# A change to a kernel

A Trainium2 kernel in Tile for eight cores. Each change is traced through the code before it is run; then its result is given, and at the end why.

## The inputs

From the reference program:

~~~python
D_MODEL = 1024
BATCH = 1
SEQ = 512
DEPTH = 1
D_SC = 512
SC_KERNEL = 3
D_POOL = 512
POOL_WINDOWS = (2, 4, 8, 16)
N_POOL_GROUPS = 4
POOL_GROUP = D_POOL // N_POOL_GROUPS
POOL_OUT_GROUP = D_MODEL // N_POOL_GROUPS
D_CONF = 512
CONF_KERNEL = 31
N_DIFF_HEADS = 4
DIFF_HEAD_DIM = 64
D_DIFF_QK = N_DIFF_HEADS * 2 * DIFF_HEAD_DIM
D_DIFF_V = N_DIFF_HEADS * 2 * DIFF_HEAD_DIM
Q_BLOCK = 128
N_BRANCHES = 4
N_IN = 3 * D_SC + D_POOL + 2 * D_CONF + 2 * D_DIFF_QK + D_DIFF_V + N_BRANCHES * D_MODEL
D_FF = 2816
FFN_KERNEL = 3
EPS = 1e-6
kernel_name = "hybrid_parallel_gated_mixers"
_first_inputs = setup_float32
_narrow_inputs = setup_float32
~~~

## The kernel

This version passes the check below.

~~~python
import numpy as np
from concourse import bass, mybir
BF = mybir.dt.bfloat16
FP16 = mybir.dt.float16
F32 = mybir.dt.float32
ALL = ("core_a", "core_b", "hbm")
Q4 = ("core_a", "core_b")
GROUP = [list(range(8))]
ACT = mybir.ActivationFunctionType
OP = mybir.AluOpType
EPS = 1e-6
NEG = -1e30
HALO = 32
OWN = 256
LOC = HALO + OWN
S = 512
def input_shard_spec():
    return {
        "sc_conv": (None, None, Q4),
        "sc_out": (None, None, Q4),
        "pool_w": (None, Q4, None, None),
        "pool_scale": (None, Q4),
        "conf_conv": (None, None, Q4),
        "conf_conv_b": (None, Q4),
        "conf_ln_g": (None, Q4),
        "conf_ln_b": (None, Q4),
        "conf_out": (None, None, Q4),
        "diff_out": (None, None, Q4),
        "ffn_down": (None, ALL, None),
    }
def _bf16(a):
    import ml_dtypes
    return np.ascontiguousarray(a.astype(ml_dtypes.bfloat16))
def _masks():
    out = np.zeros((2, 128, 896), np.float32)
    for h in range(2):
        row0 = h * 256 + np.arange(128)[:, None]
        out[h, :, 0:384] = np.where(np.arange(384)[None] <= row0, 0.0, -NEG)
        out[h, :, 384:896] = np.where(np.arange(512)[None] <= row0 + 128, 0.0, -NEG)
    return out
def _halo():
    out = np.ones((2, 96, 1), np.float32)
    out[0, 0:HALO] = 0.0
    return out
def _bands():
    out = np.zeros((8, 128, 512), np.float32)
    s = np.arange(128)[:, None]
    t = np.arange(128)[None, :]
    for g, w in enumerate((2, 4, 8, 16)):
        inside = (s <= t) & (s > t - w)
        edge = inside / np.minimum(t + 1, w) - (s == t)
        inner = inside / w - (s == t)
        before = (s - 128 > t - w) / w
        for h in range(2):
            o = out[2 * g + h]
            o[:, 0:128] = inner if h else edge
            o[:, 128:256] = inner
            o[:, 256:384] = before
            if h:
                o[0:HALO, 384:512] = before[128 - HALO:]
    return out
def kernel(tc, ins, outs):
    nc = tc.nc
    pid = nc.partition_id()
    q4 = nc.snap(pid // 2)
    half = nc.snap(pid % 2)
    E = mybir.EngineType
    with tc.sbuf_pool(name="sb", bufs=1) as pool, tc.psum_pool(name="ps", bufs=7) as psum:
        with tc.manual_schedule(engines={E.PE, E.DVE, E.Activation, E.Pool, E.SP}):
            _body(tc, nc, pool, psum, ins, outs, pid, q4, half)
def _body(tc, nc, pool, psum, ins, outs, pid, q4, half):
    def sb(shape, name, dt=BF, tag=None):
        return pool.tile(shape, dt, name=name, tag=tag or name)
    def ps():
        return psum.tile([128, 512], F32, name="ps", tag="ps")
    def psb(dt=BF):
        return psum.tile([128, 1024], dt, name="psb", tag="ps")
    mm, tr = nc.tensor.matmul, nc.tensor.transpose
    V, A, P = nc.vector, nc.scalar, nc.gpsimd
    AX = mybir.AxisListType.X
    I32 = mybir.dt.int32
    ident_d = nc.inline_tensor(_bf16(np.eye(128)), name="ident_c")
    masks_d = nc.inline_tensor(_bf16(_masks()), name="masks_c")
    bands_d = nc.inline_tensor(_bf16(_bands()), name="bands_c")
    halo_d = nc.inline_tensor(_halo(), name="halo_c")
    xw = sb([96, 3, 1024], "xw")
    ident = sb([128, 128], "ident")
    hm = sb([96, 1], "hm", F32)
    ones_bf = sb([128, 512], "ones_bf")
    V.memset(ones_bf[:, 0:128], 1.0)
    V.memset(ones_bf[:, 128:], 1.0)
    junk = sb([128, 1024], "junk")
    xin = ins["x"][0]
    nc.sync.dma_start(out=xw[:, 1, :], in_=xin[bass.ds(half * 256 + 64, 96), :])
    nc.gpsimd.dma_start(out=ident[:], in_=ident_d[:, :])
    nc.scalar.dma_start(out=xw[HALO:96, 0, :], in_=xin[bass.ds(half * 256, 64), :])
    A.activation(junk[:, 0:1], ones_bf[:, 0:1], ACT.Sqrt)
    nc.sync.dma_start(out=xw[0:HALO, 0, :], in_=xin[bass.ds(half * 224, HALO), :])
    nc.scalar.dma_start(out=xw[:, 2, :], in_=xin[bass.ds(half * 256 + 160, 96), :])
    nc.scalar.dma_start(out=hm[:], in_=halo_d[bass.ds(half, 1), :, :].rearrange("o p n -> (o p) n"))
    parB = sb([32, 128], "parB")
    V.memset(parB[:], 0.0)
    nhalf = sb([128, 2], "nhalf", F32)
    V.memset(nhalf[:], -0.5)
    qTz = sb([128, 2, 256], "qTz", FP16)
    V.memset(qTz[:], 0.0)
    ones_f = sb([64, 128], "ones_f", F32)
    V.memset(ones_f[:], 1.0)
    parA = sb([8, 128], "parA")
    parC = sb([31, 128], "parC")
    parD = sb([10, 128], "parD")
    parK = sb([2, 128], "parK")
    fcv = sb([6, 352], "fcv")
    nc.gpsimd.dma_start(out=parC[:, :], in_=ins["conf_conv"][0])
    nc.gpsimd.dma_start(out=parA[:, :], in_=ins["mix_norm"][0].rearrange("(k p) -> k p", p=128))
    R = {n: i for i, n in enumerate(("conf_conv_b", "conf_ln_g", "conf_ln_b", "diff_subln",
                                     "lambda_q1", "lambda_k1", "lambda_q2", "lambda_k2", "sc_conv"))}
    def prow(eng, n, cols=128, c0=0, rows=1):
        src = ins[n][0] if rows > 1 else ins[n][:, :]
        return eng.dma_start(out=parB[R[n]:R[n] + rows, c0:c0 + cols], in_=src)
    chain = []
    def load(out, in_, depth=4):
        d = nc.sync.dma_start(out=out, in_=in_)
        if len(chain) >= depth:
            tc.add_manual_dep(d.ins, chain[-depth].ins.name, mybir.DependencyInfo(mybir.DependencyClass.Sync, mybir.DependencyReason.DATA), reason="pace")
        chain.append(d)
    wz_src = ins["w_in"][0][:, 0:4608].rearrange("(k p) (i q n) -> p k i q n", p=128, i=9, q=4)
    wz = sb([128, 8, 9, 128], "wz")
    slot = {"q": 0, "k": 1, "a": 2, "g": 3, "v": 4, "pool": 5, "b": 6, "c": 7, "x": 8}
    col = {"b": 0, "c": 1, "x": 2, "pool": 3, "a": 4, "g": 5, "q": 6, "k": 7, "v": 8}
    def load_z(n):
        load(out=wz[:, :, slot[n], :], in_=wz_src[:, :, col[n], bass.ds(q4, 1), :])
    def wzt(n, k):
        return wz[:, k, slot[n], :]
    masks = sb([128, 896], "masks")
    bands = sb([128, 512], "bands")
    for n in ("q", "k", "g"):
        load_z(n)
    for d in range(2):
        nc.sync.dma_start(out=parK[0:1, 64 * d:64 * d + 64], in_=ins["q_norm"][:, :])
        nc.sync.dma_start(out=parK[1:2, 64 * d:64 * d + 64], in_=ins["k_norm"][:, :])
    for n in ("a", "v", "pool", "c"):
        load_z(n)
    prow(nc.sync, "conf_conv_b")
    prow(nc.sync, "lambda_q1", 64)
    prow(nc.sync, "lambda_k1", 64)
    prow(nc.sync, "lambda_q2", 64)
    prow(nc.sync, "lambda_k2", 64)
    prow(nc.sync, "sc_conv", rows=3)
    prow(nc.sync, "diff_subln")
    nc.sync.dma_start(out=masks[:], in_=masks_d[bass.ds(half, 1), :, :].rearrange("o p n -> (o p) n"))
    load_z("x")
    prow(nc.sync, "conf_ln_g")
    prow(nc.sync, "conf_ln_b")
    load_z("b")
    wg = sb([128, 8, 4, 256], "wg")
    wg_src = ins["w_in"][0][:, 4608:8704].rearrange("(k p) (b q n) -> p k b q n", p=128, b=4, q=4)
    def load_g(b):
        for k in (0, 4):
            load(out=wg[:, k:k + 4, b, :], in_=wg_src[:, k:k + 4, b, bass.ds(q4, 1), :])
    load_g(1)
    nc.sync.dma_start(out=bands[:], in_=bands_d[bass.ds(pid, 1), :, :].rearrange("o p n -> (o p) n"))
    pw = sb([128, 256], "pw")
    nc.sync.dma_start(out=pw[:], in_=ins["pool_w"][0, 0])
    nc.sync.dma_start(out=parD[0:2, :], in_=ins["pool_scale"][0].rearrange("(a p) -> a p", p=128))
    nc.sync.dma_start(out=parD[2:10, :], in_=ins["ffn_norm"][0].rearrange("(k p) -> k p", p=128))
    fc_src = ins["ffn_conv"][0].rearrange("t (g n) -> t g n", g=2)
    wout = {}
    xo = sb([64, 1024], "xo")
    for t, (n, b) in enumerate((("sc_out", 0), ("conf_out", 2), ("diff_out", 3))):
        load_g(b)
        wout[n] = sb([128, 4, 256], n)
        load(out=wout[n][:], in_=ins[n][0].rearrange("(q p) n -> p q n", p=128))
        nc.sync.dma_start(out=fcv[2 * t:2 * t + 2, :], in_=fc_src[t, :, bass.ds(pid * 352, 352)])
    for h in range(2):
        nc.sync.dma_start(out=xo[h * 32:(h + 1) * 32, :], in_=ins["x"][0, bass.ds(pid * 32 + h * 256, 32), :])
    wo = sb([128, 8, 1024], "wo")
    wo_src = ins["w_o"][0].rearrange("(k p) n -> p k n", p=128)
    for n in range(0, 1024, 256):
        for k in (0, 4):
            load(out=wo[:, k:k + 4, n:n + 256], in_=wo_src[:, k:k + 4, n:n + 256], depth=3)
    wup = sb([128, 8, 2, 352], "wup")
    wup_src = ins["ffn_up"][0].rearrange("(k p) (g n) -> p k g n", p=128, g=2)
    FT = [(0, 128), (128, 128), (256, 96)]
    wdn = sb([128, 3, 1024], "wdn")
    def late_loads(after):
        for g in range(2):
            for k in (0, 4):
                load(out=wup[:, k:k + 4, g, :], in_=wup_src[:, k:k + 4, g, bass.ds(pid * 352, 352)])
                if (g, k) == (0, 0):
                    tc.add_manual_dep(chain[-1].ins, after.ins.name, mybir.DependencyInfo(mybir.DependencyClass.Sync, mybir.DependencyReason.DATA), reason="late")
        for i, (o, n) in enumerate(FT):
            load(out=wdn[0:n, i, :], in_=ins["ffn_down"][0, o:o + n, :])
    stall = sb([128, 8, 4], "stall", F32)
    gat = sb([128, 8, OWN], "gat")
    gsc = sb([128, 8, OWN], "gsc")
    gcf = sb([128, 8, OWN], "gcf")
    mrow = sb([128, 8, 2, 32], "mrow")
    kall = sb([128, 8, 256], "kall", FP16)
    vall = sb([128, 8, 256], "vall")
    import contextlib
    es = contextlib.ExitStack()
    cc = es.enter_context(tc.collective(replica_groups=GROUP, shared_outs=[t[:] for t in (stall, gsc, gat, gcf, mrow, kall, vall)], sems=7))
    REP = "R p f -> S p R f"
    def rsqrt_pool(out, ssum, mul, n):
        V.tensor_scalar(out, ssum, mul, EPS, OP.mult, OP.add)
        P.tensor_tensor(out, out, nhalf[0:out.shape[0], 0:n], OP.pow)
    warm = psum.tile([128, 512], F32, name="warm", tag="warm", bufs=1)
    def warm_up(n):
        for _ in range(n):
            mm(warm[:], ones_bf[:, 0:128], ones_bf[:], start=True, stop=True)
    warm_up(3)
    ident16 = sb([128, 128], "ident16", FP16)
    V.tensor_copy(ident16[:], ident[:])
    ppA = sb([128, 8], "ppA", F32)
    wcol = sb([128, 31], "wcol")
    parps = psb()
    tr(parps[:, 0:31], parC[:, :], ident[0:31, 0:31])
    warm_up(1)
    tr(parps[:, 32:40], parA[:, :], ident[0:8, 0:8])
    warm_up(2)
    dconv = sb([128, 31, 128], "dconv")
    def diag_pool(j0, n):
        P.affine_select(dconv[:, j0:j0 + n, :], wcol[:, j0:j0 + n].unsqueeze(2).broadcast_to([128, n, 128]),
                        pattern=[[0, n], [1, 128]], compare_op=OP.is_equal, fill=0.0, base=0, channel_multiplier=-1)
    ssum = sb([128, 6], "ssum", F32)
    rstd = sb([128, 3], "rstd", F32)
    junk2 = sb([128, 512], "junk2")
    diag = sb([96, 3, 96], "diag", FP16)
    hL = sb([128, 8, LOC], "hL", FP16)
    hps = [ps() for _ in range(7)] + [warm]
    def squares(t):
        A.activation(junk[0:96, 0:512], xw[:, t, 0:512], ACT.Square, scale=1.0 / 32, accum_out=ssum[0:96, t:t + 1])
        V.tensor_tensor_reduce(junk2[0:96, :], xw[:, t, 512:], xw[:, t, 512:], 1.0 / 1024, EPS, OP.mult, OP.add, ssum[0:96, 3 + t:4 + t])
    def root(t):
        A.activation(rstd[0:96, t:t + 1], ssum[0:96, t:t + 1], ACT.Sqrt, bias=ssum[0:96, 3 + t:4 + t])
    def scaled_identity(t):
        V.reciprocal(rstd[0:96, t:t + 1], rstd[0:96, t:t + 1])
        if t == 0:
            V.tensor_scalar(diag[:, t, :], ident[0:96, 0:96], rstd[0:96, t:t + 1], hm[:, 0:1], OP.mult, OP.mult)
        else:
            V.tensor_scalar(diag[:, t, :], ident[0:96, 0:96], rstd[0:96, t:t + 1], None, OP.mult)
    def transpose_own(t):
        for k in range(8):
            mm(hps[k][:, t * 96:(t + 1) * 96], xw[:, t, k * 128:(k + 1) * 128], diag[:, t, :], start=True, stop=True)
    squares(1)
    root(1)
    squares(0)
    V.tensor_copy(wcol[:], parps[:, 0:31])
    V.tensor_copy(ppA[:], parps[:, 32:40])
    scaled_identity(1)
    root(0)
    squares(2)
    scaled_identity(0)
    root(2)
    scaled_identity(2)
    for t in (1, 0, 2):
        transpose_own(t)
    diag_pool(0, 16)
    diag_pool(16, 15)
    for k in range(8):
        if k % 2 == 0:
            V.tensor_scalar(hL[:, k, :], hps[k][:, 0:LOC], ppA[:, k:k + 1], None, OP.mult)
        else:
            A.activation(hL[:, k, :], hps[k][:, 0:LOC], ACT.Copy, scale=ppA[:, k:k + 1])
    kq = ps()
    for t in range(2):
        for k in range(8):
            mm(kq[:, t * 256:(t + 1) * 256], hL[:, k, HALO + t * 128:HALO + (t + 1) * 128],
               wz[:, k, 0:2, :].rearrange("p a b -> p (a b)"), start=k == 0, stop=k == 7)
    ksq = sb([128, 512], "ksq")
    kss = sb([128, 8], "kss", F32)
    krs = sb([128, 8], "krs", F32)
    A.activation(junk[:, 0:1], ones_bf[:, 0:1], ACT.Tanh)
    A.activation(ksq[:], kq[:], ACT.Square)
    V.tensor_reduce(kss[:], ksq[:].rearrange("p (t d) -> p t d", d=64), AX, OP.add)
    aps, gps = ps(), ps()
    NC_ = OWN + 30
    for k in range(8):
        mm(gps[:, 0:NC_], wzt("g", k), hL[:, k, 2:LOC], start=k == 0, stop=k == 7)
    kgps = psb()
    tr(kgps[:, 0:2], parK[:], ident[0:2, 0:2])
    for k in range(8):
        mm(aps[:, 0:NC_], wzt("a", k), hL[:, k, 2:LOC], start=k == 0, stop=k == 7)
    th = sb([128, NC_], "th")
    A.activation(th[:], gps[:, 0:NC_], ACT.Tanh, scale=0.5)
    xv = sb([128, 8], "nx", F32)
    y = sb([128, 8], "ny", F32)
    t_ = sb([128, 8], "nt", F32)
    kqn = sb([128, 512], "kqn", FP16)
    yg = sb([128, NC_], "yg")
    kgc = sb([128, 2], "kgc", F32)
    kg = sb([128, 1], "kg", F32)
    V.tensor_scalar(xv[:], kss[:], 1.0 / 64, EPS, OP.mult, OP.add)
    V.tensor_scalar(t_[:].bitcast(I32), xv[:].bitcast(I32), 1, None, OP.logical_shift_right)
    V.tensor_scalar(y[:].bitcast(I32), t_[:].bitcast(I32), -1.0, float(0x5F3759DF), OP.mult, OP.add)
    NIT = 3
    for it in range(NIT):
        V.tensor_tensor(t_[:], y[:], y[:], OP.mult)
        V.scalar_tensor_tensor(t_[:], t_[:], -0.5, xv[:], OP.mult, OP.mult)
        V.scalar_tensor_tensor(krs[:] if it == NIT - 1 else y[:], t_[:], 1.5, y[:], OP.add, OP.mult)
        if it == 1:
            V.tensor_copy(kgc[:], kgps[:, 0:2])
    V.tensor_scalar(kg[:], kgc[:, 0:1], kgc[:, 1:2], -0.125, OP.mult, OP.mult)
    V.tensor_tensor(kqn[:].rearrange("p (t d) -> p t d", d=64), kq[:].rearrange("p (t d) -> p t d", d=64),
                    krs[:].unsqueeze(2).broadcast_to([128, 8, 64]), OP.mult)
    V.scalar_tensor_tensor(yg[:], th[:], 1.0, aps[:, 0:NC_], OP.add, OP.mult)
    vz = sb([128, 2, 2, 128], "vz")
    def vz_rows(i):
        v_ = ps()
        for t in range(2):
            for k in range(8):
                mm(v_[:, t * 128:t * 128 + 128], hL[:, k, HALO + t * 128:HALO + (t + 1) * 128], wz[:, k, 4 + i, :], start=k == 0, stop=k == 7)
        A.copy(vz[:, i, :, :], v_[:, 0:256].rearrange("p (t n) -> p t n", t=2))
    vz_rows(0)
    cc.remote_dma_broadcast_einops(vall[:], vz[:, 0, :, :].rearrange("p t n -> p (t n)"), remote_sem=cc.sems[6], repeat=REP)
    ktp = psb(FP16)
    for i in range(4):
        tr(ktp[:, i * 128:(i + 1) * 128], kqn[:, i * 128:(i + 1) * 128], ident16[:])
    cps = ps()
    for j in range(16):
        mm(cps[:, 0:OWN], dconv[:, j, :], yg[:, j:j + OWN], start=j == 0, stop=False)
    ktv = ktp[:, 0:512].rearrange("p (t qk n) -> p t qk n", t=2, qk=2)
    kTo = sb([128, 2, 128], "kTo", FP16)
    V.tensor_scalar(kTo[:], ktv[:, :, 1, :], kg[:, 0:1], None, OP.mult)
    V.tensor_copy(qTz[0:64, 0, :].rearrange("p (t n) -> p t n", t=2), ktv[0:64, :, 0, :])
    V.tensor_copy(qTz[64:128, 1, :].rearrange("p (t n) -> p t n", t=2), ktv[64:128, :, 0, :])
    cc.remote_dma_broadcast_einops(kall[:], kTo[:].rearrange("p a b -> p (a b)"), remote_sem=cc.sems[5], repeat=REP)
    vz_rows(1)
    for j in range(16, 31):
        mm(cps[:, 0:OWN], dconv[:, j, :], yg[:, j:j + OWN], start=False, stop=j == 30)
    pp = sb([128, 32], "pp", F32)
    parps = psb()
    tr(parps[:, 0:32], parB[:], ident[0:32, 0:32])
    V.tensor_copy(pp[:], parps[:, 0:32])
    def par(n, i=0, p=128):
        return pp[0:p, R[n] + i:R[n] + i + 1]
    lp = sb([64, 2], "lp")
    V.tensor_tensor(lp[:, 0:1], par("lambda_q1", p=64), par("lambda_k1", p=64), OP.mult)
    V.tensor_tensor(lp[:, 1:2], par("lambda_q2", p=64), par("lambda_k2", p=64), OP.mult)
    yc2 = sb([128, 2 * OWN], "yc2")
    A.activation(yc2[:, 0:OWN], cps[:, 0:OWN], ACT.Identity, bias=par("conf_conv_b"), scale=0.5)
    A.activation(yc2[:, OWN:], yc2[:, 0:OWN], ACT.Square)
    ccps, cxps, cbps = ps(), ps(), ps()
    def sc_mm(p_, n, lo):
        for k in range(8):
            mm(p_[:, 0:LOC - lo], wzt(n, k), hL[:, k, lo:LOC], start=k == 0, stop=k == 7)
    sc_mm(ccps, "c", 30)
    c_sb = sb([128, 258], "c_sb")
    A.copy(c_sb[:], ccps[:, 0:258])
    lps = ps()
    mm(lps[:, 0:2], ones_bf[0:64, 0:128], lp[:], start=True, stop=True)
    le = sb([128, 2], "le", F32)
    A.activation(le[:], lps[:, 0:2], ACT.Exp)
    nlam = sb([128, 1], "nlam", F32)
    V.tensor_scalar(nlam[:], le[:, 1:2], le[:, 0:1], -0.2, OP.subtract, OP.add)
    hzp = ps()
    for k in range(8):
        mm(hzp[0:HALO, 0:128], hL[:, k, 0:HALO], wzt("pool", k), start=k == 0, stop=k == 7)
    zph = sb([HALO, 128], "zph")
    A.copy(zph[:], hzp[0:HALO, 0:128])
    stp = lps
    for i in range(4):
        mm(stp[:, 4 + i:5 + i], yc2[:, i * 128:(i + 1) * 128], ones_bf[:, 0:1], start=True, stop=True)
    st = sb([128, 4], "st", F32)
    V.tensor_copy(st[:], stp[:, 4:8])
    cc.wait_inc(cc.sems[5], 16, acquire=[kall[:]])
    cc.remote_dma_broadcast_einops(stall[:], st[:], remote_sem=cc.sems[0], repeat=REP)
    sc_mm(cxps, "x", 30)
    kT = sb([128, 512], "kT", FP16)
    V.tensor_copy(kT[:].rearrange("p (h n) -> p h n", h=2), kall[:, bass.ds(q4 * 2, 2), :])
    tiles = ((0, 384), (1, 512))
    rl = sb([128, 4], "rl", F32)
    lsum = sb([128, 4], "lsum", F32)
    nmx = sb([128, 4], "nmx", F32)
    p_t = []
    for t, nk in tiles:
        for m in range(2):
            i = t * 2 + m
            sps = ps()
            mm(sps[:, 0:nk], qTz[:, m, t * 128:(t + 1) * 128], kT[:, 0:nk], start=True, stop=True)
            ns = sb([128, nk], f"ns{i}", F32)
            V.tensor_tensor_reduce(ns[:], masks[:, t * 384:t * 384 + nk], sps[:, 0:nk], 1.0, 3.0e38, OP.add, OP.min, nmx[:, i:i + 1])
            p = sb([128, nk], f"p{i}")
            A.activation(p[:], ns[:], ACT.Exp, bias=nmx[:, i:i + 1], scale=-1.0, accum_out=lsum[:, i:i + 1])
            p_t.append(p)
    a_sb = []
    def softmax_out(t, nk):
        V.reciprocal(rl[:, 2 * t:2 * t + 2], lsum[:, 2 * t:2 * t + 2])
        a1 = sb([128, nk], f"a1{t}")
        V.tensor_scalar(a1[:], p_t[2 * t][:], rl[:, 2 * t:2 * t + 1], None, OP.mult)
        a2 = sb([128, nk], f"a2{t}")
        V.tensor_scalar(a2[:], p_t[2 * t + 1][:], rl[:, 2 * t + 1:2 * t + 2], nlam[:, 0:1], OP.mult, OP.mult)
        a = sb([128, nk], f"a{t}")
        V.tensor_tensor(a[:], a1[:], a2[:], OP.add)
        a_sb.append(a)
    softmax_out(*tiles[0])
    softmax_out(*tiles[1])
    cc.wait_inc(cc.sems[6], 16, acquire=[vall[:]])
    v_sb = sb([128, 4, 128], "v_sb")
    P.tensor_copy(v_sb[:].rearrange("p (h t) n -> p h (t n)", h=2), vall[:, bass.ds(q4 * 2, 2), :])
    cc.wait_inc(cc.sems[0], 16, acquire=[stall[:]])
    sc_mm(cbps, "b", 32)
    tot = sb([128, 4], "tot", F32)
    V.tensor_reduce(tot[:], stall[:].rearrange("p (q h) f -> p h f q", h=2)[:, bass.ds(half, 1), :, :], AX, OP.add)
    mv = sb([128, 6], "mv", F32)
    V.tensor_scalar(mv[:, 0:2], tot[:, 0:2], 1.0 / 512, None, OP.mult)
    V.tensor_tensor(mv[:, 2:4], mv[:, 0:2], mv[:, 0:2], OP.mult)
    V.scalar_tensor_tensor(mv[:, 2:4], tot[:, 2:4], 1.0 / 512, mv[:, 2:4], OP.mult, OP.subtract)
    rsqrt_pool(mv[:, 4:6], mv[:, 2:4], 1.0, 2)
    V.scalar_tensor_tensor(mv[:, 2:4], mv[:, 0:2], -1.0, mv[:, 4:6], OP.mult, OP.mult)
    dg = sb([128, 4, 128], "dg")
    for i in range(2):
        A.activation(dg[:, i, :], ident[:], ACT.Copy, scale=mv[:, 4 + i:5 + i])
        V.tensor_scalar(dg[:, 2 + i, :], ident[:], mv[:, 2 + i:3 + i], None, OP.mult)
    def gate_mm(b):
        gp = ps()
        for a in range(2):
            for k in range(8):
                mm(gp[:, a * 256:(a + 1) * 256], wg[:, k, b, a * 128:(a + 1) * 128], hL[:, k, HALO:], start=k == 0, stop=k == 7)
        return gp
    tg = {}
    def gate_act(b, gp):
        t = sb([128, S], f"gt{b}")
        A.activation(t[:], gp[:], ACT.Tanh, scale=0.5)
        tg[b] = t
    gate_act(1, gate_mm(1))
    atps = []
    for t, nk in tiles:
        atp = psb()
        for j in range(nk // 128):
            tr(atp[:, j * 128:(j + 1) * 128], a_sb[t][:, j * 128:(j + 1) * 128], ident[:])
        atps.append(atp)
    aT = []
    for t, nk in tiles:
        at = sb([128, nk], f"aT{t}")
        A.copy(at[:], atps[t][:, 0:nk])
        aT.append(at)
    g0 = gate_mm(0)
    mps = ps()
    mm(mps[:], ones_bf[:, 0:128], dg[:].rearrange("p a b -> p (a b)"), start=True, stop=True)
    gate_act(0, g0)
    ycn = sb([128, OWN], "ycn")
    V.tensor_tensor(ycn[:], yc2[:, 0:OWN], mps[:, 0:OWN], OP.mult)
    V.tensor_tensor(ycn[:], ycn[:], mps[:, OWN:], OP.add)
    hgb = sb([128, 2], "hgb", F32)
    V.tensor_scalar(hgb[:], pp[:, R["conf_ln_g"]:R["conf_ln_g"] + 2], 0.5, None, OP.mult)
    yt = sb([128, OWN], "yt")
    A.activation(yt[:], ycn[:], ACT.Tanh, bias=hgb[:, 1:2], scale=hgb[:, 0:1])
    ya = sb([128, OWN], "ya")
    V.tensor_scalar(ya[:], ycn[:], hgb[:, 0:1], hgb[:, 1:2], OP.mult, OP.add)
    ucf = sb([128, OWN], "ucf")
    V.scalar_tensor_tensor(ucf[:], yt[:], 1.0, ya[:], OP.add, OP.mult)
    cc.remote_dma_broadcast_einops(gcf[:], ucf[:], remote_sem=cc.sems[3], repeat=REP)
    ops = ps()
    for t, nk in tiles:
        for j in range(nk // 128):
            mm(ops[:, t * 128:(t + 1) * 128], aT[t][:, j * 128:(j + 1) * 128], v_sb[:, j, :], start=j == 0, stop=j == nk // 128 - 1)
    oss = sb([128, 2], "oss", F32)
    ors = sb([128, 2], "ors", F32)
    ojk = sb([128, 128], "ojk")
    for t in range(2):
        A.activation(ojk[:], ops[:, t * 128:(t + 1) * 128], ACT.Square, accum_out=oss[:, t:t + 1])
    cx = sb([128, 258], "cx")
    V.tensor_tensor(cx[:], c_sb[:], cxps[:, 0:258], OP.mult)
    sc1 = sb([128, OWN], "sc1")
    V.tensor_scalar(sc1[:], cx[:, 2:258], par("sc_conv", 2), None, OP.mult)
    V.scalar_tensor_tensor(sc1[:], cx[:, 1:257], par("sc_conv", 1), sc1[:], OP.mult, OP.add)
    rsqrt_pool(ors[:], oss[:], 1.0 / 128, 2)
    V.scalar_tensor_tensor(sc1[:], cx[:, 0:256], par("sc_conv", 0), sc1[:], OP.mult, OP.add)
    on = sb([128, 2, 128], "on")
    for t in range(2):
        V.tensor_scalar(on[:, t, :], ops[:, t * 128:(t + 1) * 128], ors[:, t:t + 1], None, OP.mult)
    usc = sb([128, OWN], "usc")
    V.tensor_tensor(usc[:], sc1[:], cbps[:, 0:OWN], OP.mult)
    cc.remote_dma_broadcast_einops(gsc[:], usc[:], remote_sem=cc.sems[1], repeat=REP)
    sg = sb([128, 1], "sg", F32)
    V.tensor_scalar(sg[:], par("diff_subln"), 0.8, None, OP.mult)
    pps = ps()
    mm(pps[:, 0:128], vz[:, 1, 0, :], bands[:, 0:128], start=True, stop=False)
    mm(pps[:, 0:128], zph[:], bands[0:HALO, 384:512], start=False, stop=True)
    mm(pps[:, 128:256], vz[:, 1, 1, :], bands[:, 128:256], start=True, stop=False)
    mm(pps[:, 128:256], vz[:, 1, 0, :], bands[:, 256:384], start=False, stop=True)
    g2 = gate_mm(2)
    gate_act(2, g2)
    upl = sb([128, OWN], "upl")
    A.copy(upl[:], pps[:, 0:256])
    g3 = gate_mm(3)
    otp = psb()
    for t in range(2):
        tr(otp[:, t * 128:(t + 1) * 128], on[:, t, :], ident[:])
    uat = sb([128, OWN], "uat")
    uat_i = A.activation(uat[:], otp[:, 0:OWN], ACT.Copy, scale=sg[:, 0:1])
    late_loads(uat_i)
    gate_act(3, g3)
    cc.remote_dma_broadcast_einops(gat[:], uat[:], remote_sem=cc.sems[2], repeat=REP)
    for i, g in ((3, gcf), (1, gsc), (2, gat)):
        cc.wait_inc(cc.sems[i], 16, acquire=[g[:]])
    ppD = sb([128, 16], "ppD", F32)
    fcw = sb([128, 3, 8], "fcw", F32)
    V.memset(fcw[:], 0.0)
    parps = psb()
    tr(parps[:, 0:10], parD[:], ident[0:10, 0:10])
    for i, (o, n) in enumerate(FT):
        tr(parps[0:n, 16 + i * 8:16 + i * 8 + 6], fcv[:, o:o + n], ident[0:6, 0:6])
    V.tensor_copy(ppD[:, 0:10], parps[:, 0:10])
    merged = sb([128, S], "merged")
    yps = ps()
    tpl = sb([128, S], "tpl")
    for a in range(2):
        mm(yps[:, a * 256:(a + 1) * 256], pw[:, a * 128:(a + 1) * 128], upl[:], start=True, stop=True)
        V.tensor_scalar(tpl[:, a * 256:(a + 1) * 256], tg[1][:, a * 256:(a + 1) * 256], 1.0, ppD[:, a:a + 1], OP.add, OP.mult)
    V.tensor_tensor(merged[:], tpl[:], yps[:], OP.mult)
    xTo = sb([128, 512], "xTo")
    xtp = psb()
    for k in range(8):
        tr(xtp[:, k * 64:(k + 1) * 64], xo[:, k * 128:(k + 1) * 128], ident[0:64, 0:64])
    A.copy(xTo[:], xtp[:, 0:512])
    for b, n, g in ((2, "conf_out", gcf), (0, "sc_out", gsc), (3, "diff_out", gat)):
        yps = ps()
        for a in range(2):
            for k in range(4):
                mm(yps[:, a * 256:(a + 1) * 256], wout[n][:, k, a * 128:(a + 1) * 128], g[:, bass.ds(half + 2 * k, 1), :].rearrange("p o f -> p (o f)"), start=k == 0, stop=k == 3)
        m = sb([128, S], f"mb{b}")
        for c in ((0, 512),) if b != 3 else ((0, 256), (256, 512)):
            c = slice(*c)
            V.scalar_tensor_tensor(m[:, c], tg[b][:, c], 1.0, yps[:, c], OP.add, OP.mult)
            V.tensor_tensor(merged[:, c], merged[:, c], m[:, c], OP.add)
    cc.remote_dma_broadcast_einops(mrow[:], merged[:].rearrange("p (a x) -> p a x", a=2), remote_sem=cc.sems[4], rearrange="R p a (S f) -> S p R a f")
    warm_up(8)
    cc.wait_inc(cc.sems[4], 16, acquire=[mrow[:]])
    es.close()
    V.tensor_copy(fcw[:, 0:2, 0:6], parps[:, 16:32].rearrange("p (a b) -> p a b", b=8)[:, :, 0:6])
    V.tensor_copy(fcw[0:96, 2, 0:6], parps[0:96, 32:38])
    fch = sb([128, 3, 8], "fch", F32)
    V.tensor_scalar(fch[:], fcw[:], 0.5, None, OP.mult)
    x1 = sb([128, 512], "x1")
    x1s = sb([128, 512], "x1s")
    x1g = sb([128, 8, 64], "x1g")
    rbo = sb([128, 64], "rbo")
    rball = sb([128, 512], "rball")
    h2T = [sb([128, 4, 512], f"h2T{i}", tag=("hL", "dconv")[i]) for i in range(2)]
    with tc.collective(replica_groups=GROUP, shared_outs=[t[:] for t in h2T] + [rball[:]], sems=3) as cc:
        sps = ps()
        dpss = []
        for i in range(2):
            dps = ps()
            dpss.append(dps)
            for n in range(4):
                for k in range(8):
                    mm(dps[:, n * 64:(n + 1) * 64], wo[:, k, (4 * i + n) * 128:(4 * i + n + 1) * 128], mrow[:, 2 * (k // 2):2 * (k // 2) + 2, k % 2, :], start=k == 0, stop=k == 7)
            c = slice(i * 256, i * 256 + 256)
            V.scalar_tensor_tensor(x1[:, c], dps[:, 0:256], 0.5, xTo[:, c], OP.mult, OP.add)
            V.tensor_tensor(x1g[:, 4 * i:4 * i + 4, :], x1[:, c].rearrange("p (k f) -> p k f", f=64), ppD[:, 2 + 4 * i:6 + 4 * i].unsqueeze(2).broadcast_to([128, 4, 64]), OP.mult)
            A.activation(x1s[:, c], x1[:, c], ACT.Square)
            cc.remote_dma_broadcast_einops(h2T[i][:], x1g[:, 4 * i:4 * i + 4, :], remote_sem=cc.sems[i], repeat="R p k f -> S p k (R f)")
        warm_up(4)
        for n in range(8):
            mm(sps[0:64, 0:1], x1s[:, n * 64:(n + 1) * 64], ones_bf[:, 0:1], start=n == 0, stop=n == 7)
        r2 = sb([64, 1], "r2", F32)
        rsqrt_pool(r2[:], sps[0:64, 0:1], 1.0 / 1024, 1)
        d2 = sb([64, 64], "d2", F32)
        V.tensor_scalar(d2[:], ident[0:64, 0:64], r2[:, 0:1], None, OP.mult)
        warm_up(3)
        rb = ps()
        mm(rb[:, 0:64], ones_f[:], d2[:], start=True, stop=True)
        V.tensor_copy(rbo[:], rb[:, 0:64])
        cc.remote_dma_broadcast_einops(rball[:], rbo[:], remote_sem=cc.sems[2], repeat="R p f -> S p (R f)")
        cc.wait_inc(cc.sems[0], 16, acquire=[h2T[0][:]])
        cc.wait_inc(cc.sems[1], 16, acquire=[h2T[1][:]])
        cc.wait_inc(cc.sems[2], 16, acquire=[rball[:]])
    warm_up(4)
    late = sb([128, 9, 1024], "late", tag="wz")
    h2r = [[late[:, k // 4, (k % 4) * 256:(k % 4) * 256 + 256] if h == 0 else late[:, 2 + k // 4, (k % 4) * 256:(k % 4) * 256 + 256] for k in range(8)] for h in range(2)]
    rc = [[sb([128, 8, 4, 32], f"rc{h}{p}") for p in range(2)] for h in range(2)]
    res = [sb([32, 8, 1024], f"res{h}", tag=("wg", "wo")[h]) for h in range(2)]
    es = contextlib.ExitStack()
    cc = es.enter_context(tc.collective(replica_groups=GROUP, shared_outs=[t[:] for t in rc[0] + rc[1] + res], sems=6))
    def norm_rows(h):
        for k in range(8):
            eng = V if h == 0 else P
            eng.tensor_tensor(h2r[h][k].rearrange("p (r f) -> p r f", r=8), h2T[k // 4][:, k % 4, :].rearrange("p (r h f) -> p h r f", r=8, h=2)[:, h],
                              rball[:].rearrange("p (r h f) -> p h r f", r=8, h=2)[:, h], OP.mult)
    act = [sb([128, 3, 256], f"act{h}") for h in range(2)]
    u_sb = [sb([128, 2, 514], f"u{i}") for i in range(3)]
    for i in range(3):
        V.memset(u_sb[i][:, :, 0:2], 0.0)
    norm_rows(0)
    norm_rows(1)
    def up_mm(i, h):
        o, n = FT[i]
        if (i, h) == (0, 0):
            u = [ps(), ps()]
            for k in range(8):
                for g in range(2):
                    mm(u[g][0:n, 0:256], wup[:, k, g, o:o + n], h2r[h][k], start=k == 0, stop=k == 7)
            return [u[0][0:n, 0:256], u[1][0:n, 0:256]]
        u = ps()
        for g in range(2):
            for k in range(8):
                mm(u[0:n, g * 256:(g + 1) * 256], wup[:, k, g, o:o + n], h2r[h][k], start=k == 0, stop=k == 7)
        return [u[0:n, 0:256], u[0:n, 256:512]]
    tiles_ = {}
    def taps(i, h, ups, before):
        n = FT[i][1]
        lo, hi = h * 256, h * 256 + 256
        u = u_sb[i]
        cv = [sb([128, 256], f"c{i}{g}{h}", tag=f"c{i}{g}") for g in range(2)]
        e = sb([128, 256], f"e{i}{h}", tag=f"e{i}")
        cw = (fch, fcw)
        def first(g):
            A.copy(u[0:n, g, 2 + lo:2 + hi], ups[g])
            A.activation(cv[g][0:n, :], ups[g], ACT.Copy, scale=cw[g][0:n, i, 4 + g:5 + g])
        def tap(g, d):
            V.scalar_tensor_tensor(cv[g][0:n, :], u[0:n, g, d + lo:d + hi], cw[g][0:n, i, 2 * d + g:2 * d + g + 1], cv[g][0:n, :], OP.mult, OP.add)
        first(0)
        if before:
            gate_a(*before)
        first(1)
        A.activation(e[0:n, :], u[0:n, 1, lo:hi], ACT.Copy, scale=fcw[0:n, i, 1:2])
        tap(0, 1)
        if before:
            gate_b(*before)
        tap(0, 0)
        tap(1, 1)
        V.tensor_tensor(cv[1][0:n, :], cv[1][0:n, :], e[0:n, :], OP.add)
        tiles_[i, h] = cv
    def gate_a(i, h):
        n = FT[i][1]
        t = sb([128, 256], f"ft{i}{h}", tag=f"ft{i}")
        A.activation(t[0:n, :], tiles_[i, h][0][0:n, :], ACT.Tanh)
        tiles_[i, h].append(t)
    def gate_b(i, h):
        n = FT[i][1]
        c0, c1, t = tiles_[i, h]
        V.scalar_tensor_tensor(t[0:n, :], t[0:n, :], 1.0, c0[0:n, :], OP.add, OP.mult)
        (V if (i, h) == (2, 1) else P).tensor_tensor(act[h][0:n, i, :], t[0:n, :], c1[0:n, :], OP.mult)
    dn = [[late[:, 4 + 2 * h + p, :].rearrange("p (a n) -> p a n", a=4) for p in range(2)] for h in range(2)]
    def down_mm(h, p):
        dps = []
        for b in range(2):
            dp = ps()
            for a in range(2):
                n8 = p * 4 + b * 2 + a
                for i, (o, n) in enumerate(FT):
                    mm(dp[:, a * 256:(a + 1) * 256], wdn[0:n, i, n8 * 128:(n8 + 1) * 128], act[h][0:n, i, :], start=i == 0, stop=i == 2)
            dps.append(dp)
        return dps
    def down_send(h, p, dps):
        for b in range(2):
            o = dn[h][p][:, 2 * b:2 * b + 2, :].rearrange("p a n -> p (a n)")
            if b == 0:
                A.copy(o, dps[b][:])
            else:
                V.tensor_copy(o, dps[b][:])
        cc.remote_dma_broadcast_einops(rc[h][p][:], dn[h][p], remote_sem=cc.sems[2 * h + p], rearrange="R p a (S f) -> S p R a f")
    order = [(i, h) for h in range(2) for i in range(3)]
    for j, (i, h) in enumerate(order):
        taps(i, h, up_mm(i, h), order[j - 1] if j else None)
    gate_a(2, 1)
    gate_b(2, 1)
    out_v = outs[0][0].rearrange("(h r f) n -> h f r n", h=2, r=8)
    fo = [sb([32, 1024], f"fo{h}") for h in range(2)]
    def part_sum(h, p):
        cc.wait_inc(cc.sems[2 * h + p], 16, acquire=[rc[h][p][:]])
        op = ps()
        mm(op[:, 0:128], ident[:], x1[:].rearrange("p (k h f) -> p h k f", k=8, h=2)[:, h, 4 * p:4 * p + 4, :], start=True, stop=False)
        for r in range(8):
            mm(op[:, 0:128], ident[:], rc[h][p][:, r, :, :], start=False, stop=r == 7)
        o = sb([128, 128], f"os{h}{p}")
        V.tensor_copy(o[:], op[:, 0:128])
        return o
    def part_rows(h, p, o):
        rp = psb()
        for a in range(4):
            tr(rp[0:32, a * 128:(a + 1) * 128], o[:, a * 32:(a + 1) * 32], ident[:])
        if p == 0:
            A.copy(fo[h][:, 0:512], rp[0:32, 0:512])
        else:
            V.tensor_copy(fo[h][:, 512:1024], rp[0:32, 0:512])
    def send_rows(h):
        cc.remote_dma_broadcast_einops(res[h][:], fo[h][:], remote_sem=cc.sems[4 + h], repeat="R p f -> S p R f")
    def store(h):
        cc.wait_inc(cc.sems[4 + h], 16, acquire=[res[h][:]])
        for b in range(2):
            eng = nc.sync if b == 0 else nc.scalar
            eng.dma_start(out=out_v[h][:, 4 * b:4 * b + 4, :], in_=res[h][:, 4 * b:4 * b + 4, :])
    down_send(0, 0, down_mm(0, 0))
    down_send(0, 1, down_mm(0, 1))
    down_send(1, 0, down_mm(1, 0))
    down_send(1, 1, down_mm(1, 1))
    o0 = [part_sum(0, p) for p in range(2)]
    for p in range(2):
        part_rows(0, p, o0[p])
    send_rows(0)
    warm_up(2)
    o1 = [part_sum(1, p) for p in range(2)]
    for p in range(2):
        part_rows(1, p, o1[p])
    send_rows(1)
    for h in range(2):
        store(h)
    es.close()
~~~

## The check

Each version is built for the chip and then run in the instruction-level simulator with its race detector on. The run must end, and the outputs must be finite and agree with the reference within bounds. A version can fail by a data race, a semaphore race, a deadlock, NaN or inf, wrong values, a read of memory that it has not written, or a refusal by the build. The simulator fills memory that was never written with NaN and refuses most reads of bytes that still belong to an earlier tile. Tile gives a tile its slot at its first write; tiles of one tag take their slots in the order in which the code first writes them, while other ready work may be reordered; a deadlock over slots is found when the kernel is built. The race detector takes semaphore waits and drains, with what follows from them, as order. Queue order serves between TensorE's matmuls and transposes, except in the row-tile case below; on another engine it does not order a compute instruction's write after an earlier compute instruction's read, whatever the distance. It also counts as data races, when nothing orders them, two engines on one PSUM bank and 32-partition quadrant, reads included; two matmuls from different row tiles of one tiling mode into one bank and quadrant; and two Pool instructions in which different Q7 cores both read or both write the same 16 partitions, the cores being counted from each operand's start partition. A wait on an engine's compute instruction covers its earlier compute instructions. Most reads of SBUF or PSUM bytes last written under another tensor's name are refused, padding included.

## Change 1, to the kernel above

~~~diff
--- before.py
+++ after.py
@@ -100,12 +100,12 @@
     nc.scalar.dma_start(out=hm[:], in_=halo_d[bass.ds(half, 1), :, :].rearrange("o p n -> (o p) n"))
     parB = sb([32, 128], "parB")
     V.memset(parB[:], 0.0)
+    eps = sb([128, 1], "eps", F32)
+    V.memset(eps[:], EPS)
     nhalf = sb([128, 2], "nhalf", F32)
     V.memset(nhalf[:], -0.5)
     qTz = sb([128, 2, 256], "qTz", FP16)
     V.memset(qTz[:], 0.0)
-    ones_f = sb([64, 128], "ones_f", F32)
-    V.memset(ones_f[:], 1.0)
     parA = sb([8, 128], "parA")
     parC = sb([31, 128], "parC")
     parD = sb([10, 128], "parD")
@@ -118,6 +118,8 @@
     def prow(eng, n, cols=128, c0=0, rows=1):
         src = ins[n][0] if rows > 1 else ins[n][:, :]
         return eng.dma_start(out=parB[R[n]:R[n] + rows, c0:c0 + cols], in_=src)
+    for n in ("conf_conv_b", "lambda_q1", "lambda_k1", "lambda_q2", "lambda_k2"):
+        prow(nc.gpsimd, n, 64 if n[0] == "l" else 128)
     chain = []
     def load(out, in_, depth=4):
         d = nc.sync.dma_start(out=out, in_=in_)
@@ -141,17 +143,8 @@
         nc.sync.dma_start(out=parK[1:2, 64 * d:64 * d + 64], in_=ins["k_norm"][:, :])
     for n in ("a", "v", "pool", "c"):
         load_z(n)
-    prow(nc.sync, "conf_conv_b")
-    prow(nc.sync, "lambda_q1", 64)
-    prow(nc.sync, "lambda_k1", 64)
-    prow(nc.sync, "lambda_q2", 64)
-    prow(nc.sync, "lambda_k2", 64)
-    prow(nc.sync, "sc_conv", rows=3)
-    prow(nc.sync, "diff_subln")
     nc.sync.dma_start(out=masks[:], in_=masks_d[bass.ds(half, 1), :, :].rearrange("o p n -> (o p) n"))
     load_z("x")
-    prow(nc.sync, "conf_ln_g")
-    prow(nc.sync, "conf_ln_b")
     load_z("b")
     wg = sb([128, 8, 4, 256], "wg")
     wg_src = ins["w_in"][0][:, 4608:8704].rearrange("(k p) (b q n) -> p k b q n", p=128, b=4, q=4)
@@ -183,24 +176,28 @@
     wup_src = ins["ffn_up"][0].rearrange("(k p) (g n) -> p k g n", p=128, g=2)
     FT = [(0, 128), (128, 128), (256, 96)]
     wdn = sb([128, 3, 1024], "wdn")
-    def late_loads(after):
-        for g in range(2):
-            for k in (0, 4):
-                load(out=wup[:, k:k + 4, g, :], in_=wup_src[:, k:k + 4, g, bass.ds(pid * 352, 352)])
-                if (g, k) == (0, 0):
-                    tc.add_manual_dep(chain[-1].ins, after.ins.name, mybir.DependencyInfo(mybir.DependencyClass.Sync, mybir.DependencyReason.DATA), reason="late")
+    def held(d, after):
+        tc.add_manual_dep(d.ins, after.ins.name, mybir.DependencyInfo(mybir.DependencyClass.Sync, mybir.DependencyReason.DATA), reason="late")
+    def load_wup(parts, after):
+        for j, (g, k) in enumerate(parts):
+            load(out=wup[:, k:k + 4, g, :], in_=wup_src[:, k:k + 4, g, bass.ds(pid * 352, 352)])
+            if j == 0:
+                held(chain[-1], after)
+    def load_wdn(after):
         for i, (o, n) in enumerate(FT):
             load(out=wdn[0:n, i, :], in_=ins["ffn_down"][0, o:o + n, :])
+            if i == 0:
+                held(chain[-1], after)
     stall = sb([128, 8, 4], "stall", F32)
     gat = sb([128, 8, OWN], "gat")
     gsc = sb([128, 8, OWN], "gsc")
     gcf = sb([128, 8, OWN], "gcf")
-    mrow = sb([128, 8, 2, 32], "mrow")
+    mrow = [sb([128, 8, 32], f"mrow{a}") for a in range(2)]
     kall = sb([128, 8, 256], "kall", FP16)
     vall = sb([128, 8, 256], "vall")
     import contextlib
     es = contextlib.ExitStack()
-    cc = es.enter_context(tc.collective(replica_groups=GROUP, shared_outs=[t[:] for t in (stall, gsc, gat, gcf, mrow, kall, vall)], sems=7))
+    cc = es.enter_context(tc.collective(replica_groups=GROUP, shared_outs=[t[:] for t in (stall, gsc, gat, gcf, *mrow, kall, vall)], sems=8))
     REP = "R p f -> S p R f"
     def rsqrt_pool(out, ssum, mul, n):
         V.tensor_scalar(out, ssum, mul, EPS, OP.mult, OP.add)
@@ -256,8 +253,14 @@
     scaled_identity(2)
     for t in (1, 0, 2):
         transpose_own(t)
+        if t == 1:
+            for k in range(2):
+                mm(hps[k][:, LOC:512], ones_bf[:, 0:128], ones_bf[:, 0:512 - LOC], start=True, stop=True)
     diag_pool(0, 16)
     diag_pool(16, 15)
+    prow(nc.gpsimd, "sc_conv", rows=3)
+    for n in ("diff_subln", "conf_ln_g", "conf_ln_b"):
+        prow(nc.gpsimd, n)
     for k in range(8):
         if k % 2 == 0:
             V.tensor_scalar(hL[:, k, :], hps[k][:, 0:LOC], ppA[:, k:k + 1], None, OP.mult)
@@ -408,14 +411,23 @@
     V.tensor_tensor(mv[:, 2:4], mv[:, 0:2], mv[:, 0:2], OP.mult)
     V.scalar_tensor_tensor(mv[:, 2:4], tot[:, 2:4], 1.0 / 512, mv[:, 2:4], OP.mult, OP.subtract)
     rsqrt_pool(mv[:, 4:6], mv[:, 2:4], 1.0, 2)
+    cx = sb([128, 258], "cx")
+    V.tensor_tensor(cx[:], c_sb[:], cxps[:, 0:258], OP.mult)
+    sc1 = sb([128, OWN], "sc1")
+    V.tensor_scalar(sc1[:], cx[:, 2:258], par("sc_conv", 2), None, OP.mult)
+    V.scalar_tensor_tensor(sc1[:], cx[:, 1:257], par("sc_conv", 1), sc1[:], OP.mult, OP.add)
+    V.scalar_tensor_tensor(sc1[:], cx[:, 0:256], par("sc_conv", 0), sc1[:], OP.mult, OP.add)
+    usc = sb([128, OWN], "usc")
+    V.tensor_tensor(usc[:], sc1[:], cbps[:, 0:OWN], OP.mult)
+    cc.remote_dma_broadcast_einops(gsc[:], usc[:], remote_sem=cc.sems[1], repeat=REP)
+    sg = sb([128, 1], "sg", F32)
+    V.tensor_scalar(sg[:], par("diff_subln"), 0.8, None, OP.mult)
+    hgb = sb([128, 2], "hgb", F32)
+    V.tensor_scalar(hgb[:], pp[:, R["conf_ln_g"]:R["conf_ln_g"] + 2], 0.5, None, OP.mult)
     V.scalar_tensor_tensor(mv[:, 2:4], mv[:, 0:2], -1.0, mv[:, 4:6], OP.mult, OP.mult)
-    dg = sb([128, 4, 128], "dg")
-    for i in range(2):
-        A.activation(dg[:, i, :], ident[:], ACT.Copy, scale=mv[:, 4 + i:5 + i])
-        V.tensor_scalar(dg[:, 2 + i, :], ident[:], mv[:, 2 + i:3 + i], None, OP.mult)
-    def gate_mm(b):
-        gp = ps()
-        for a in range(2):
+    def gate_mm(b, cols=(0, 1), gp=None):
+        gp = gp or ps()
+        for a in cols:
             for k in range(8):
                 mm(gp[:, a * 256:(a + 1) * 256], wg[:, k, b, a * 128:(a + 1) * 128], hL[:, k, HALO:], start=k == 0, stop=k == 7)
         return gp
@@ -424,7 +436,8 @@
         t = sb([128, S], f"gt{b}")
         A.activation(t[:], gp[:], ACT.Tanh, scale=0.5)
         tg[b] = t
-    gate_act(1, gate_mm(1))
+    g1 = gate_mm(1)
+    gate_act(1, g1)
     atps = []
     for t, nk in tiles:
         atp = psb()
@@ -436,15 +449,30 @@
         at = sb([128, nk], f"aT{t}")
         A.copy(at[:], atps[t][:, 0:nk])
         aT.append(at)
+    dg = sb([128, 4, 128], "dg")
+    for i in range(2):
+        A.activation(dg[:, i, :], ident[:], ACT.Copy, scale=mv[:, 4 + i:5 + i])
+        V.tensor_scalar(dg[:, 2 + i, :], ident[:], mv[:, 2 + i:3 + i], None, OP.mult)
     g0 = gate_mm(0)
+    ops = ps()
+    for t, nk in tiles:
+        for j in range(nk // 128):
+            mm(ops[:, t * 128:(t + 1) * 128], aT[t][:, j * 128:(j + 1) * 128], v_sb[:, j, :], start=j == 0, stop=j == nk // 128 - 1)
     mps = ps()
     mm(mps[:], ones_bf[:, 0:128], dg[:].rearrange("p a b -> p (a b)"), start=True, stop=True)
+    oss = sb([128, 2], "oss", F32)
+    ors = sb([128, 2], "ors", F32)
+    ojk = sb([128, 128], "ojk")
+    for t in range(2):
+        A.activation(ojk[:], ops[:, t * 128:(t + 1) * 128], ACT.Square, accum_out=oss[:, t:t + 1])
     gate_act(0, g0)
+    rsqrt_pool(ors[:], oss[:], 1.0 / 128, 2)
     ycn = sb([128, OWN], "ycn")
     V.tensor_tensor(ycn[:], yc2[:, 0:OWN], mps[:, 0:OWN], OP.mult)
     V.tensor_tensor(ycn[:], ycn[:], mps[:, OWN:], OP.add)
-    hgb = sb([128, 2], "hgb", F32)
-    V.tensor_scalar(hgb[:], pp[:, R["conf_ln_g"]:R["conf_ln_g"] + 2], 0.5, None, OP.mult)
+    on = sb([128, 2, 128], "on")
+    for t in range(2):
+        V.tensor_scalar(on[:, t, :], ops[:, t * 128:(t + 1) * 128], ors[:, t:t + 1], None, OP.mult)
     yt = sb([128, OWN], "yt")
     A.activation(yt[:], ycn[:], ACT.Tanh, bias=hgb[:, 1:2], scale=hgb[:, 0:1])
     ya = sb([128, OWN], "ya")
@@ -452,30 +480,6 @@
     ucf = sb([128, OWN], "ucf")
     V.scalar_tensor_tensor(ucf[:], yt[:], 1.0, ya[:], OP.add, OP.mult)
     cc.remote_dma_broadcast_einops(gcf[:], ucf[:], remote_sem=cc.sems[3], repeat=REP)
-    ops = ps()
-    for t, nk in tiles:
-        for j in range(nk // 128):
-            mm(ops[:, t * 128:(t + 1) * 128], aT[t][:, j * 128:(j + 1) * 128], v_sb[:, j, :], start=j == 0, stop=j == nk // 128 - 1)
-    oss = sb([128, 2], "oss", F32)
-    ors = sb([128, 2], "ors", F32)
-    ojk = sb([128, 128], "ojk")
-    for t in range(2):
-        A.activation(ojk[:], ops[:, t * 128:(t + 1) * 128], ACT.Square, accum_out=oss[:, t:t + 1])
-    cx = sb([128, 258], "cx")
-    V.tensor_tensor(cx[:], c_sb[:], cxps[:, 0:258], OP.mult)
-    sc1 = sb([128, OWN], "sc1")
-    V.tensor_scalar(sc1[:], cx[:, 2:258], par("sc_conv", 2), None, OP.mult)
-    V.scalar_tensor_tensor(sc1[:], cx[:, 1:257], par("sc_conv", 1), sc1[:], OP.mult, OP.add)
-    rsqrt_pool(ors[:], oss[:], 1.0 / 128, 2)
-    V.scalar_tensor_tensor(sc1[:], cx[:, 0:256], par("sc_conv", 0), sc1[:], OP.mult, OP.add)
-    on = sb([128, 2, 128], "on")
-    for t in range(2):
-        V.tensor_scalar(on[:, t, :], ops[:, t * 128:(t + 1) * 128], ors[:, t:t + 1], None, OP.mult)
-    usc = sb([128, OWN], "usc")
-    V.tensor_tensor(usc[:], sc1[:], cbps[:, 0:OWN], OP.mult)
-    cc.remote_dma_broadcast_einops(gsc[:], usc[:], remote_sem=cc.sems[1], repeat=REP)
-    sg = sb([128, 1], "sg", F32)
-    V.tensor_scalar(sg[:], par("diff_subln"), 0.8, None, OP.mult)
     pps = ps()
     mm(pps[:, 0:128], vz[:, 1, 0, :], bands[:, 0:128], start=True, stop=False)
     mm(pps[:, 0:128], zph[:], bands[0:HALO, 384:512], start=False, stop=True)
@@ -485,13 +489,14 @@
     gate_act(2, g2)
     upl = sb([128, OWN], "upl")
     A.copy(upl[:], pps[:, 0:256])
-    g3 = gate_mm(3)
+    g3 = gate_mm(3, (0,))
     otp = psb()
     for t in range(2):
         tr(otp[:, t * 128:(t + 1) * 128], on[:, t, :], ident[:])
+    gate_mm(3, (1,), g3)
     uat = sb([128, OWN], "uat")
     uat_i = A.activation(uat[:], otp[:, 0:OWN], ACT.Copy, scale=sg[:, 0:1])
-    late_loads(uat_i)
+    load_wup(((0, 0), (1, 0)), uat_i)
     gate_act(3, g3)
     cc.remote_dma_broadcast_einops(gat[:], uat[:], remote_sem=cc.sems[2], repeat=REP)
     for i, g in ((3, gcf), (1, gsc), (2, gat)):
@@ -516,6 +521,7 @@
     for k in range(8):
         tr(xtp[:, k * 64:(k + 1) * 64], xo[:, k * 128:(k + 1) * 128], ident[0:64, 0:64])
     A.copy(xTo[:], xtp[:, 0:512])
+    A.activation(junk[:, 0:1], ones_bf[:, 0:1], ACT.Sqrt)
     for b, n, g in ((2, "conf_out", gcf), (0, "sc_out", gsc), (3, "diff_out", gat)):
         yps = ps()
         for a in range(2):
@@ -525,10 +531,14 @@
         for c in ((0, 512),) if b != 3 else ((0, 256), (256, 512)):
             c = slice(*c)
             V.scalar_tensor_tensor(m[:, c], tg[b][:, c], 1.0, yps[:, c], OP.add, OP.mult)
-            V.tensor_tensor(merged[:, c], merged[:, c], m[:, c], OP.add)
-    cc.remote_dma_broadcast_einops(mrow[:], merged[:].rearrange("p (a x) -> p a x", a=2), remote_sem=cc.sems[4], rearrange="R p a (S f) -> S p R a f")
+            merged_i = V.tensor_tensor(merged[:, c], merged[:, c], m[:, c], OP.add)
+            if b == 3:
+                a = c.start // 256
+                cc.remote_dma_broadcast_einops(mrow[a][:], merged[:, c], remote_sem=cc.sems[4 + 3 * a], rearrange="R p (S f) -> S p R f")
+    load_wup(((0, 4), (1, 4)), merged_i)
     warm_up(8)
-    cc.wait_inc(cc.sems[4], 16, acquire=[mrow[:]])
+    for a in range(2):
+        cc.wait_inc(cc.sems[4 + 3 * a], 16, acquire=[mrow[a][:]])
     es.close()
     V.tensor_copy(fcw[:, 0:2, 0:6], parps[:, 16:32].rearrange("p (a b) -> p a b", b=8)[:, :, 0:6])
     V.tensor_copy(fcw[0:96, 2, 0:6], parps[0:96, 32:38])
@@ -538,33 +548,38 @@
     x1s = sb([128, 512], "x1s")
     x1g = sb([128, 8, 64], "x1g")
     rbo = sb([128, 64], "rbo")
+    std = sb([128, 64], "std", F32)
     rball = sb([128, 512], "rball")
     h2T = [sb([128, 4, 512], f"h2T{i}", tag=("hL", "dconv")[i]) for i in range(2)]
     with tc.collective(replica_groups=GROUP, shared_outs=[t[:] for t in h2T] + [rball[:]], sems=3) as cc:
         sps = ps()
-        dpss = []
+        part = []
         for i in range(2):
-            dps = ps()
-            dpss.append(dps)
+            d = [ps(), ps()]
+            part.append(d)
+        xr = sb([128, 512], "xr", F32)
+        def wo_mm(i, a):
             for n in range(4):
-                for k in range(8):
-                    mm(dps[:, n * 64:(n + 1) * 64], wo[:, k, (4 * i + n) * 128:(4 * i + n + 1) * 128], mrow[:, 2 * (k // 2):2 * (k // 2) + 2, k % 2, :], start=k == 0, stop=k == 7)
+                for k in range(4):
+                    mm(part[i][a][:, n * 64:(n + 1) * 64], wo[:, 2 * k + a, (4 * i + n) * 128:(4 * i + n + 1) * 128], mrow[a][:, 2 * k:2 * k + 2, :], start=k == 0, stop=k == 3)
+        for i in range(2):
+            wo_mm(i, 0)
             c = slice(i * 256, i * 256 + 256)
-            V.scalar_tensor_tensor(x1[:, c], dps[:, 0:256], 0.5, xTo[:, c], OP.mult, OP.add)
+            V.scalar_tensor_tensor(xr[:, c], part[i][0][:, 0:256], 0.5, xTo[:, c], OP.mult, OP.add)
+        for i in range(2):
+            wo_mm(i, 1)
+            c = slice(i * 256, i * 256 + 256)
+            V.scalar_tensor_tensor(x1[:, c], part[i][1][:, 0:256], 0.5, xr[:, c], OP.mult, OP.add)
             V.tensor_tensor(x1g[:, 4 * i:4 * i + 4, :], x1[:, c].rearrange("p (k f) -> p k f", f=64), ppD[:, 2 + 4 * i:6 + 4 * i].unsqueeze(2).broadcast_to([128, 4, 64]), OP.mult)
             A.activation(x1s[:, c], x1[:, c], ACT.Square)
             cc.remote_dma_broadcast_einops(h2T[i][:], x1g[:, 4 * i:4 * i + 4, :], remote_sem=cc.sems[i], repeat="R p k f -> S p k (R f)")
-        warm_up(4)
+        warm_up(1)
         for n in range(8):
-            mm(sps[0:64, 0:1], x1s[:, n * 64:(n + 1) * 64], ones_bf[:, 0:1], start=n == 0, stop=n == 7)
-        r2 = sb([64, 1], "r2", F32)
-        rsqrt_pool(r2[:], sps[0:64, 0:1], 1.0 / 1024, 1)
-        d2 = sb([64, 64], "d2", F32)
-        V.tensor_scalar(d2[:], ident[0:64, 0:64], r2[:, 0:1], None, OP.mult)
-        warm_up(3)
-        rb = ps()
-        mm(rb[:, 0:64], ones_f[:], d2[:], start=True, stop=True)
-        V.tensor_copy(rbo[:], rb[:, 0:64])
+            mm(sps[:, 0:64], ones_bf[:, 0:128], x1s[:, n * 64:(n + 1) * 64], start=n == 0, stop=n == 7)
+        A.activation(std[:], sps[:, 0:64], ACT.Sqrt, bias=eps[:, 0:1], scale=1.0 / 1024)
+        A.activation(junk[:, 0:1], ones_bf[:, 0:1], ACT.Tanh)
+        rbo_i = V.reciprocal(rbo[:], std[:])
+        load_wdn(rbo_i)
         cc.remote_dma_broadcast_einops(rball[:], rbo[:], remote_sem=cc.sems[2], repeat="R p f -> S p (R f)")
         cc.wait_inc(cc.sems[0], 16, acquire=[h2T[0][:]])
         cc.wait_inc(cc.sems[1], 16, acquire=[h2T[1][:]])
~~~

### Trace

1. Hunks, in order.
   - Setup: `eps` [128,1] F32 added; `ones_f` removed.
   - `parB` rows now load from `nc.gpsimd`, five early and four after `diag_pool`.
   - `late_loads` splits into `held`, `load_wup` and `load_wdn`.
   - `mrow` becomes two [128,8,32] tiles; `sems=8`.
   - Two filler matmuls write `hps[0..1][:, 288:512]`.
   - The `cx`/`sc1`/`usc` block, `sg` and `hgb` move up; `dg` moves below the `aT` copies; `ops`, `oss`, `ors` and `on` move up.
   - `gate_mm` takes `cols` and `gp`; gate 3 is split around `otp`.
   - Two sends of `merged`, on sems 4 and 7.
   - The `wo` product splits into `part[i][a]` with F32 `xr`; the norm becomes `sps` [128,64], `std`, reciprocal, `rbo`.

2. `parB` writers. `V.memset(parB[:], 0.0)` precedes every `prow`, and Tile tracks that write against each DMA. Row 0 is `conf_conv_b`, rows 1-3 are `conf_ln_g`, `conf_ln_b` and `diff_subln`, 4-7 the lambdas, 8-10 `sc_conv`. All nine names are loaded once. Does the Pool queue stall in a circle? The early rows wait only for a memset; the late rows follow `diag_pool`, which needs `wcol`, from `parC`, loaded first. The reader `tr(parps[:, 0:32], parB[:], ...)` comes after all in the text. No cast arises: the same sources went to the same bf16 tile over SP, whose DMA cannot cast.

3. Filler matmuls. LOC=288, so the output is 224 columns and the moving operand is `ones_bf[:, 0:224]`: shapes agree. Does `start=True` damage columns 96:192, written by t=1? The Trainium skill's PSUM page says such a matmul clears written bits over the bank, not data. Each `transpose_own` write is a complete group, and t=0 and t=2 start afresh, so nothing accumulates on cleared bits. The reads take 0:288 only.

4. The moved conv block. `cx` reads `c_sb` (SBUF) and `cxps` (PSUM): one PSUM input. `usc` reads `sc1` and `cbps`; `cbps` is written by `sc_mm(cbps, "b", 32)` earlier in PE order. `pp` is already filled. `mv[:, 2:4]` is rewritten after the Pool `pow` into `mv[:, 4:6]`; the RAW edge is tracked. `hgb` is read later by `yt`. The send on `cc.sems[1]` is still one per core, and the wait of 16 remains.

5. Could the new order close a cycle among engines? PE: g1, atp0, atp1, g0, ops, mps, pps, g2, g3(a=0), otp, g3(a=1). ACT: gate 1, two `aT` copies, two `dg`, two `ojk`, gate 0, `yt`, gate 2, `upl`, `uat`, gate 3. DVE: usc, mv, dg, the `ors` prelude, ycn, on, ya, ucf. `dg` on ACT needs `mv` only. `ojk` needs `ops`, which needs `aT` and `v_sb`. The `ors` prelude needs `oss`. `ycn` needs `mps`, which needs `dg`. `on` needs Pool's `pow`. `otp` needs `on`. Every edge points backwards.

6. PSUM slots, seven under tag `ps`, first writes in order: cxps, four score tiles, cbps, g1, atp0, atp1, g0, ops, mps, pps, g2, g3, otp, parps. The score tiles are freed by DVE's min reductions, cxps by `cx` and cbps by `usc`; g1 is freed by gate 1, atp0 and atp1 by the `aT` copies, and g0 by gate 0. That ACT instruction needs g0 and stands behind `dg`, which needs `mv`, and `ojk`, which needs `ops`; PE has already passed g0 and `ops`. No deadlock arises.

7. Gate 3 in two halves. `gp = gp or ps()` reuses the first tile if a tile is truthy, which the code does not print but nothing contradicts. Columns 0:256 finish before columns 256:512 start, so the second `start=True` clears bits of a finished group. `gate_act(3, g3)` follows both. `otp` is another tile and bank.

8. Two engines on one bank? `ops` is read by ACT (`ojk`) and DVE (`on`). `on` needs `ors`, which needs both `oss` columns, so the reads are ordered by real dependencies. `part` and `xr` are DVE only; `sps` is ACT only.

9. Split sends. For b=3, c runs over 0:256 (a=0) and 256:512 (a=1); semaphores 4 and 7 are within 8. `"R p (S f) -> S p R f"` splits 256 into 8×32, matching [128,8,32]. DVE writes the second half while the first is sent: the bytes are disjoint. Both semaphores are waited at 16 with their own `acquire` before `es.close()`.

10. Index of the `wo` product. Before: chunk k used R = 2*(k//2)..+1 and a = k%2. Now chunk `2*k+a` uses `mrow[a][:, 2*k:2*k+2, :]`: k=0,a=0 is chunk 0 with cores 0,1; k=1,a=1 is chunk 3 with cores 2,3; k=3,a=1 is chunk 7 with cores 6,7. These match. Each n has its own columns, groups run one after another, with `stop=k == 3`. `xr = 0.5*part0 + xTo`, then `x1 = 0.5*part1 + xr`: same sum. Five tiles are live (four parts and `sps`), with `parps` released by DVE before `xr`: within seven.

11. The norm. `mm(sps[:, 0:64], ones_bf[:, 0:128], x1s[...])` sums partitions and gives the token sum on every one of 128 partitions; n=0..7 accumulate. `Sqrt(sps/1024 + eps)` then reciprocal equals the former power -0.5. Bias `eps[:, 0:1]` is F32 on 128 partitions, memset first. Does a bf16 output of `V.reciprocal` trip a precision check? It is elementwise, not an accumulation. Removed `ones_f`, `r2` and `d2` have no remaining reader. The ScalarE page says a load is put before every activation that needs one, so the Sqrt/Tanh dummies only prefetch; `junk` is never read.

12. Held loads. `wup` parts (0,0),(1,0) wait for `uat_i`; (0,4),(1,4) wait for the last `merged_i`; `wdn` waits for `rbo_i`. Together all four `wup` quarters and three `wdn` pieces are written before `up_mm` and `down_mm`. Nothing leading to `merged_i` or `rbo_i` reads `wup` or `wdn`, and each held load is issued after its target in the text.

13. Space. Growth is xr 2048, std 256, eps padded 32, less ones_f 512, d2 256, r2 32: about 1.5 KiB. The large tiles, in running bytes: inputs and weights through `wdn` 92608; exchange tiles to 114240; through `hL` 128734; through `kT` 136570; scores and softmax to 152698; through `uat` 166014; through `rball` 176638; std and xr 178942; rc, act, u 196374; the c/e/ft tags 202518; fo and os 207638. Small tiles with 32-byte padding add about 0.8 KB, near 208.4 KB against about 212,800 bytes (about 208 KiB by the SBUF page). It fits with roughly 4 KB to spare, if the builder takes nothing else.

14. No fault survives. The riskiest new access is the read of `mrow[1]` in `wo_mm(i, 1)`, closed by `cc.wait_inc(cc.sems[4 + 3 * a], 16, acquire=[mrow[a][:]])`. Space and the bf16 reciprocal keep a small residue. The forecast is a pass.

Verdict before the run: it passes the check (chance of passing: 86 in 100).

### Result

The version was refused by the build.

~~~text
ValueError: Not accumulating in float32! This might be a precision bug. Fix or silence `with nc.allow_low_precision(reason=...):`
~~~

## Why change 1 failed

Another version passed the same check. Against the failing version:

~~~diff
--- before.py
+++ after.py
@@ -578,7 +578,8 @@
             mm(sps[:, 0:64], ones_bf[:, 0:128], x1s[:, n * 64:(n + 1) * 64], start=n == 0, stop=n == 7)
         A.activation(std[:], sps[:, 0:64], ACT.Sqrt, bias=eps[:, 0:1], scale=1.0 / 1024)
         A.activation(junk[:, 0:1], ones_bf[:, 0:1], ACT.Tanh)
-        rbo_i = V.reciprocal(rbo[:], std[:])
+        with nc.allow_low_precision(reason="the root is in float32, only the factor is rounded to bf16"):
+            rbo_i = V.reciprocal(rbo[:], std[:])
         load_wdn(rbo_i)
         cc.remote_dma_broadcast_einops(rball[:], rbo[:], remote_sem=cc.sems[2], repeat="R p f -> S p (R f)")
         cc.wait_inc(cc.sems[0], 16, acquire=[h2T[0][:]])
~~~

The cause is the new line `rbo_i = V.reciprocal(rbo[:], std[:])`. `rbo = sb([128, 64], "rbo")` takes the default `dt=BF`, so this reciprocal writes bfloat16, although its input `std` is F32. The builder answers with "Not accumulating in float32! This might be a precision bug", so its check covers a `V.reciprocal` with a bf16 output, elementwise though the operation is. The message names no line; the repair pins it, since wrapping this one call in `nc.allow_low_precision(...)` is the only change and that version passes.

The rule comes from the message and the repair. In the kernel before the change `rbo` was filled by `V.tensor_copy(rbo[:], rb[:, 0:64])`, a copy, which the build accepted. The reciprocals there write `rstd` and `rl`, both F32, so none met the check.

The repair silences the check and changes no arithmetic: the sum in `sps`, the root in `std` and the eps bias stay in float32, and only the factor is rounded to bf16. The earlier copy rounded to the same dtype, so there is no numerical fault to cure.

On a chip. The build refuses this version, so no program exists and nothing reaches a chip.

The trace in hindsight. Step 11 went wrong. It asked "Does a bf16 output of `V.reciprocal` trip a precision check?" and closed with "It is elementwise, not an accumulation", assuming that such a check covers accumulations alone. Nothing printed supported that. The printed code did offer a warning: every other `V.reciprocal` writes F32 (`rstd`, `rl`), while `rbo` is declared without a dtype and so is bf16, making this the only narrow reciprocal; before the change a copy did the rounding. That contrast marks an untested operand, but does not by itself give the builder's rule. Step 14 named the bf16 reciprocal as residue, yet the forecast gave it little weight.

Step 13 sums the growth as about 1.5 KiB; its own figures, 2048 + 256 + 32 - 512 - 256 - 32, do give 1536 bytes. Step 7's unproved tile truthiness caused no refusal in the passing version.

To carry over. When a change makes `V.reciprocal` write a tile, look up the tile's dtype: a bf16 output outside `nc.allow_low_precision` is refused by the build under the accumulation message, even though the operation is elementwise and its input is F32.
